# A change to a kernel

A Trainium2 kernel in Tile for eight cores. Each change is traced through the code before it is run; then its result is given, and at the end why.

## The inputs

From the reference program:

~~~python
D_MODEL = 2048
BATCH = 1
SEQ = 256
DEPTH = 1
MIX_WIDTH = D_MODEL
HEAD_DIM = 128
ATTN_WIDTH = MIX_WIDTH // 2
ATTN_HEADS = ATTN_WIDTH // HEAD_DIM
POOL_WIDTH = MIX_WIDTH - ATTN_WIDTH
POOL_WINDOWS = (2, 4, 8, 16)
POOL_GROUPS = len(POOL_WINDOWS)
POOL_GROUP_WIDTH = POOL_WIDTH // POOL_GROUPS
IN_WIDTH = 3 * ATTN_WIDTH + POOL_WIDTH
MOBA_BLOCK = 256
MOBA_TOPK = 3
Q_CHUNK = 64
REL_BUCKETS = 32
REL_MAX_DIST = 1024
D_FF = 256 * ((8 * D_MODEL // 3 + 255) // 256)
CONV_WIDTH = 3
EPS = 1e-6
NEG = -1e30
kernel_name = 'hybrid_moba_pool_convffn'
_drawn_inputs = setup_float32
def setup_float32(seed: int = 0) -> dict:
    key = jax.random.key(0)
    ks = jax.random.split(key, 16)
    f32 = jnp.float32
    nrm = lambda k, shape, s: jax.random.normal(k, shape, f32) * s
    return {
        'x': nrm(ks[0], (BATCH, SEQ, D_MODEL), 1.0),
        'attn_norm_g': 1.0 + nrm(ks[1], (DEPTH, D_MODEL), 0.02),
        'w_in': nrm(ks[2], (DEPTH, D_MODEL, IN_WIDTH), D_MODEL ** -0.5),
        'q_norm_g': 1.0 + nrm(ks[3], (DEPTH, HEAD_DIM), 0.02),
        'k_norm_g': 1.0 + nrm(ks[4], (DEPTH, HEAD_DIM), 0.02),
        'rel_bias': nrm(ks[5], (ATTN_HEADS, REL_BUCKETS), 0.5),
        'pool_w': nrm(ks[6], (DEPTH, POOL_GROUPS, POOL_GROUP_WIDTH, POOL_GROUP_WIDTH), POOL_GROUP_WIDTH ** -0.5),
        'pool_scale': 1.0 + nrm(ks[7], (DEPTH, POOL_WIDTH), 0.1),
        'w_out': nrm(ks[8], (DEPTH, MIX_WIDTH, D_MODEL), MIX_WIDTH ** -0.5),
        'ffn_norm_g': 1.0 + nrm(ks[9], (DEPTH, D_MODEL), 0.02),
        'w_up': nrm(ks[10], (DEPTH, D_MODEL, 2 * D_FF), D_MODEL ** -0.5),
        'conv_w': nrm(ks[11], (DEPTH, CONV_WIDTH, 2 * D_FF), CONV_WIDTH ** -0.5),
        'conv_b': nrm(ks[12], (DEPTH, 2 * D_FF), 0.01),
        'w_down': nrm(ks[13], (DEPTH, D_FF, D_MODEL), D_FF ** -0.5),
    }
def setup_float32(seed=0):
    import zlib
    import numpy as np
    out = dict(_drawn_inputs(seed))
    spreads = {}
    factors = {'attn_norm_g': 4.403, 'q_norm_g': 8.0, 'k_norm_g': 8.0, 'ffn_norm_g': 4.177, 'conv_b': 8.0}
    for name, (base, spread) in spreads.items():
        noise = np.random.default_rng([zlib.crc32(name.encode()), seed]).standard_normal(out[name].shape)
        drawn = base * np.exp(spread * noise) if base else spread * noise
        out[name] = __import__('jax').numpy.asarray(drawn.astype(out[name].dtype))
    for name, factor in factors.items():
        out[name] = (out[name] * factor).astype(out[name].dtype)
    return out
def setup_inputs():
    return {k: jnp.asarray(v).astype(jnp.bfloat16) for k, v in setup_float32(0).items()}
~~~

## The kernel

This version passes the check below.

~~~python
import numpy as np
import ml_dtypes
from concourse import mybir, bass
from concourse.masks import make_identity
ACT = mybir.ActivationFunctionType
ALU = mybir.AluOpType
AX = mybir.AxisListType
BF = mybir.dt.bfloat16
F32 = mybir.dt.float32
F16 = mybir.dt.float16
EPS = 1e-6
D = 2048
FF = 5632
FC = 704
NEG = -1e30
BUCKET_STARTS = list(range(17)) + [21, 27, 35, 46, 59, 77, 99, 128, 166, 216]
def input_shard_spec():
    return {}
def bucket_table():
    tab = np.zeros((33, 384), np.float32)
    for m in range(384):
        dist = 255 - m
        if dist < 0:
            tab[32, m] = 1.0
        else:
            tab[sum(1 for s in BUCKET_STARTS if s <= dist) - 1, m] = 1.0
    return tab.astype(ml_dtypes.bfloat16)
def pool_table():
    tab = np.zeros((4, 256, 256), np.float32)
    for g, w in enumerate((2, 4, 8, 16)):
        for t in range(256):
            lo = max(t + 1 - w, 0)
            tab[g, lo:t + 1, t] = 1.0 / (t + 1 - lo)
            tab[g, t, t] -= 1.0
    return tab.reshape(4 * 256, 256).astype(ml_dtypes.bfloat16)
def kernel(tc, ins, outs):
    nc = tc.nc
    out = outs[0]
    x, w_in, w_out, w_up, w_down = ins["x"], ins["w_in"], ins["w_out"], ins["w_up"], ins["w_down"]
    onehot_d = nc.inline_tensor(bucket_table(), name="bucket_onehot")
    pool_d = nc.inline_tensor(pool_table(), name="pool_mix")
    pid = nc.sync.partition_id()
    grp = pid // 2
    from contextlib import ExitStack
    with ExitStack() as es:
        sb = es.enter_context(tc.sbuf_pool(name="sbuf", bufs=1))
        wk = es.enter_context(tc.sbuf_pool(name="work", bufs=2))
        pp = es.enter_context(tc.psum_pool(name="ps", bufs=1))
        dp = es.enter_context(tc.tile_pool(name="dram", bufs=1, space=bass.MemoryType.DRAM))
        es.enter_context(tc.manual_schedule(engines={
            mybir.EngineType.PE, mybir.EngineType.Activation, mybir.EngineType.DVE,
            mybir.EngineType.Pool, mybir.EngineType.SP}))
        g_pool = sb.tile([128, 8, 256], BF, name="g_pool")
        g_attn = sb.tile([128, 8, 256], BF, name="g_attn")
        g_h = [sb.tile([128, 8, 256], BF, name=f"g_h{m}") for m in range(2)]
        g_ss = sb.tile([128, 256], BF, name="g_ss")
        g_act = [sb.tile([128, 8, 256], BF, name=f"g_act{i}") for i in range(5)]
        g_acth = sb.tile([64, 8, 256], BF, name="g_acth")
        g_out = [sb.tile([128, 8, 256], BF, name=f"g_out{t}") for t in range(2)]
        shared = [g_pool, g_attn, *g_h, g_ss, *g_act, g_acth, *g_out]
        cc = es.enter_context(tc.collective(
            replica_groups=[list(range(8))], shared_outs=[t[:] for t in shared], sems=len(shared)))
        sems = iter(cc.sems)
        def gather(dst, src, pattern="R p f -> S p R f"):
            s = next(sems)
            inc = cc.remote_dma_broadcast_einops(dst[:], src[:], remote_sem=s, repeat=pattern)
            cc.wait_inc(s, inc, acquire=[dst[:]])
        def after(dma, ins):
            tc.add_manual_dep(dma.ins, ins.ins.name, mybir.DependencyInfo(
                mybir.DependencyClass.Sync, mybir.DependencyReason.DATA), reason="load order")
        V, A, T, sp, gp = nc.vector, nc.scalar, nc.tensor, nc.sync, nc.gpsimd
        zero = sb.tile([128, 512], BF, name="zero")
        V.memset(zero[:], 0.0)
        def keep_warm(n, bank):
            pw_ = pp.tile([128, 512], F32, name="pwarm", tag=bank)
            for _ in range(n):
                T.matmul(pw_[:], zero[:, 0:128], zero[:], start=True, stop=True)
        keep_warm(10, "b0")
        grow = sb.tile([16, 128], BF, name="grow")
        gp.dma_start(out=grow[:], in_=ins["attn_norm_g"][0].rearrange("(k p) -> k p", p=128))
        ident = sb.tile([128, 128], BF, name="ident")
        make_identity(nc, ident[:])
        onehot = sb.tile([33, 384], BF, name="onehot")
        gp.dma_start(out=onehot[:], in_=onehot_d[:, :])
        gpid = gp.partition_id()
        ggrp = gpid // 2
        idh = sb.tile([128, 128], F16, name="idh")
        V.tensor_copy(idh[:], ident[:])
        relc = sb.tile([33, 1], BF, name="relc")
        V.memset(relc[:], NEG)
        eps = sb.tile([128, 1], F32, name="eps")
        V.memset(eps[:], EPS)
        warm = sb.tile([128, 1], F32, name="warm")
        A.activation(warm[:], eps[:], ACT.Sqrt)
        ones = sb.tile([128, 128], BF, name="ones")
        V.memset(ones[:], 1.0)
        rows = sb.tile([5, 128], BF, name="rows")
        gp.dma_start(out=rows[0:1, :], in_=ins["q_norm_g"][:, :])
        gp.dma_start(out=rows[1:2, :], in_=ins["k_norm_g"][:, :])
        rv = sb.tile([128, 3], BF, name="rv")
        pb = pp.tile([128, 3], F32, name="pb", tag="b7")
        psg = pp.tile([128, 16], BF, name="psg", tag="b2")
        T.transpose(psg[:], grow[:], ident[0:16, 0:16])
        xs = [sb.tile([128, D], BF, name=f"x{t}") for t in range(2)]
        for t in range(2):
            for c in range(0, D, 1024):
                sp.dma_start(out=xs[t][:, c:c + 1024], in_=x[0, t * 128:(t + 1) * 128, c:c + 1024])
        sp.dma_start(out=relc[0:32, :], in_=ins["rel_bias"][bass.ds(pid, 1), :].rearrange("a (p f) -> (a p) f", f=1))
        xT = sb.tile([128, 16, 256], F16, name="xT")
        ssx = sb.tile([128, 2, 3], F32, name="ssx")
        rms = sb.tile([128, 2], F32, name="rms")
        rinv = sb.tile([128, 2], F32, name="rinv")
        rbf = sb.tile([128, 2], BF, name="rbf")
        fix = sb.tile([128, 2], F32, name="fix")
        rx = sb.tile([128, 2], F32, name="rx")
        epsx = sb.tile([128, 2], F32, name="epsx")
        diag = [sb.tile([128, 128], BF, name=f"diag{t}") for t in range(2)]
        junk = sb.tile([128, 1024], BF, name="junk")
        junk2 = sb.tile([128, 512], BF, name="junk2")
        gT = sb.tile([128, 16], F32, name="gT")
        col = sb.tile([128, 52], F32, name="col")
        def squares(t):
            A.activation(junk[:], xs[t][:, 0:1024], ACT.Square, accum_out=ssx[:, t, 0:1])
            V.scalar_tensor_tensor(junk2[:], xs[t][:, 1024:1536], 1.0, xs[t][:, 1024:1536],
                                   op0=ALU.mult, op1=ALU.mult, accum_out=ssx[:, t, 1:2])
            A.activation(junk[:, 0:512], xs[t][:, 1536:D], ACT.Square, accum_out=ssx[:, t, 2:3])
        def make_diag(t):
            V.tensor_reduce(rms[:, t:t + 1], ssx[:, t, :], axis=AX.X, op=ALU.add)
            A.activation(rms[:, t:t + 1], rms[:, t:t + 1], ACT.Sqrt, bias=eps[:], scale=1.0 / D)
            V.reciprocal(rinv[:, t:t + 1], rms[:, t:t + 1])
            V.tensor_scalar(diag[t][:], ident[:], rinv[:, t:t + 1], None, op0=ALU.mult)
        pts = {}
        PT_BANK = (3, 4, 5, 6, 2, 7, 3, 5)
        def xpose(t, js):
            for j in js:
                pt = pts[t, j] = pp.tile([128, 4, 128], F32, name="pt", tag=f"b{PT_BANK[4 * t + j]}")
                for k in range(4):
                    T.matmul(pt[:, k, :], xs[t][:, (4 * j + k) * 128:(4 * j + k + 1) * 128], diag[t][:],
                             start=k == 0, stop=k == 3)
        def xevac(t, j, eng):
            pt, k0 = pts[t, j], 4 * j
            if eng == "V":
                V.tensor_tensor(xT[:, k0:k0 + 4, t * 128:(t + 1) * 128], pt[:],
                                gT[:, k0:k0 + 4].unsqueeze(2).to_broadcast([128, 4, 128]), op=ALU.mult)
            else:
                for k in range(4):
                    A.activation(xT[:, k0 + k, t * 128:(t + 1) * 128], pt[:, k, :], ACT.Identity,
                                 scale=gT[:, k0 + k:k0 + k + 1])
        pqk = [pp.tile([128, 256], F32, name=f"pqk{t}", tag=f"b{t}") for t in range(2)]
        def proj(t, ks):
            for k in ks:
                T.matmul(pqk[t][:], xT[:, k, t * 128:(t + 1) * 128], wA[:, k, 0:256], start=k == 0, stop=k == 15)
        for c in range(3):
            T.matmul(pb[:, c:c + 1], onehot[:, c * 128:(c + 1) * 128], relc[:], start=c == 0, stop=c == 2)
        squares(0)
        make_diag(0)
        V.tensor_copy(gT[:], psg[:])
        rv_done = V.tensor_copy(rv[:], pb[:])
        strip = dp.tile([1, 384], BF, name="strip")
        strip_done = gp.dma_start(out=strip[0].rearrange("(c p) -> p c", p=128), in_=rv[:])
        gp.dma_start(out=rows[2:3, :], in_=ins["pool_scale"][:, bass.ds(gpid * 128, 128)])
        gp.dma_start(out=rows[3:5, :], in_=ins["ffn_norm_g"][0:1, bass.ds(gpid * 256, 256)].rearrange("a (j c) -> (a j) c", c=128))
        flip = sb.tile([128, 128], BF, name="flip")
        gp.memset(flip[:], 0.0)
        gp.affine_select(out=flip[:], in_=flip[:], compare_op=ALU.not_equal, fill=1.0, base=-127,
                         pattern=[[1, 128]], channel_multiplier=1)
        bias = sb.tile([128, 256], BF, name="bias")
        strip_r = strip[:, :].rearrange("a f -> (a f)")
        gp.dma_start(out=bias[:], in_=bass.AP(strip_r.tensor, strip_r.offset, [[1, 128], [1, 256]]))
        pm = sb.tile([128, 2, 256], BF, name="pm")
        gp.dma_start(out=pm[:], in_=pool_d[bass.ds(ggrp * 256, 256), :].rearrange("(k p) t -> p k t", p=128))
        pw = sb.tile([128, 2, 128], BF, name="pw")
        gp.dma_start(out=pw[:], in_=ins["pool_w"][0].rearrange("g (k p) d -> p (g k) d", p=128)[:, bass.ds(ggrp * 2, 2), bass.ds(gpid % 2 * 128, 128)])
        crow = sb.tile([4, 2, FC], BF, name="crow")
        gp.dma_start(out=crow[0:3, :, :], in_=ins["conv_w"][0].rearrange("i (h f) -> i h f", h=2)[:, :, bass.ds(gpid * FC, FC)])
        gp.dma_start(out=crow[3:4, :, :], in_=ins["conv_b"].rearrange("i (h f) -> i h f", h=2)[:, :, bass.ds(gpid * FC, FC)])
        blk = sb.tile([128, 16], BF, name="blk")
        gp.memset(blk[:], 1.0)
        gp.affine_select(out=blk[:], in_=blk[:], compare_op=ALU.is_ge, fill=0.0, base=0,
                         pattern=[[-8, 16]], channel_multiplier=1)
        gp.affine_select(out=blk[:], in_=blk[:], compare_op=ALU.is_ge, fill=0.0, base=7,
                         pattern=[[8, 16]], channel_multiplier=-1)
        ub = [sb.tile([128, 2, 258], BF, name=f"ub{i}") for i in range(2)]
        for i in range(2):
            gp.memset(ub[i][:, :, 0:2], 0.0)
        wA = sb.tile([128, 16, 640], BF, name="wA")
        wiv = w_in[0].rearrange("(k p) c -> p k c", p=128)
        held = {}
        for k, n in ((0, 4), (4, 4), (8, 4), (12, 2), (14, 2)):
            for s in range(2):
                held[s, k] = sp.dma_start(out=wA[:, k:k + n, s * 128:(s + 1) * 128],
                                          in_=wiv[:, k:k + n, bass.ds(s * 1024 + pid * 128, 128)])
        for k in range(0, 16, 4):
            held[3, k] = sp.dma_start(out=wA[:, k:k + 4, 384:640], in_=wiv[:, k:k + 4, bass.ds(3072 + grp * 256, 256)])
        for k in range(0, 16, 4):
            sp.dma_start(out=wA[:, k:k + 4, 256:384], in_=wiv[:, k:k + 4, bass.ds(2048 + pid * 128, 128)])
        after(held[0, 8], rv_done)
        after(held[3, 4], strip_done)
        xmy = sb.tile([128, 2, 256], BF, name="xmy")
        sp.dma_start(out=xmy[:], in_=x[0].rearrange("(t p) c -> p t c", p=128)[:, :, bass.ds(pid * 256, 256)])
        wO = sb.tile([128, 16, 256], BF, name="wO")
        wov = w_out[0].rearrange("(k p) c -> p k c", p=128)
        for k in (8, 12, 0, 4):
            sp.dma_start(out=wO[:, k:k + 4, :], in_=wov[:, k:k + 4, bass.ds(pid * 256, 256)])
        wU = sb.tile([128, 2, 8, 2 * FC], BF, name="wU")
        wuv = w_up[0].rearrange("(R m p) c -> p m R c", m=2, p=128)
        wUh = sb.tile([128, 2, 8, 128], BF, name="wUh")
        def load_up(c0, cn, m):
            return [sp.dma_start(out=wU[:, m, r:r + 4, h_ * FC + c0:h_ * FC + c0 + cn],
                                 in_=wuv[:, m, r:r + 4, bass.ds(base + pid * FC + c0, cn)])
                    for h_, base in enumerate((0, FF)) for r in range(0, 8, 4)]
        upA0 = load_up(384, 320, 0)
        upA1 = load_up(384, 320, 1)
        upB0 = load_up(0, 384, 0)
        upB1 = load_up(0, 384, 1)
        wD = sb.tile([128, 5, 8, 256], BF, name="wD")
        wDh = sb.tile([64, 8, 256], BF, name="wDh")
        wdv = w_down[0].rearrange("(R q) c -> q R c", q=FC)
        for i in (3, 4, 5, 0, 1, 2):
            if i == 5:
                sp.dma_start(out=wDh[:], in_=wdv[640:704, :, bass.ds(pid * 256, 256)])
                continue
            for r in range(0, 8, 4):
                sp.dma_start(out=wD[:, i, r:r + 4, :], in_=wdv[i * 128:(i + 1) * 128, r:r + 4, bass.ds(pid * 256, 256)])
        xpose(0, range(4))
        squares(1)
        xevac(0, 0, "V")
        make_diag(1)
        xevac(0, 1, "A")
        xevac(0, 2, "V")
        xevac(0, 3, "A")
        proj(0, range(0, 4))
        xpose(1, range(4))
        xevac(1, 0, "V")
        xevac(1, 1, "V")
        xevac(1, 3, "A")
        xevac(1, 2, "V")
        V.tensor_copy(rbf[:], rinv[:])
        V.tensor_tensor(fix[:], rbf[:], rms[:], op=ALU.mult)
        V.reciprocal(rx[:], fix[:])
        V.tensor_tensor(fix[:], fix[:], fix[:], op=ALU.mult)
        V.tensor_scalar(epsx[:], fix[:], EPS, None, op0=ALU.mult)
        proj(0, range(4, 12))
        proj(1, range(0, 12))
        prow = pp.tile([128, 8], BF, name="prow", tag="b3")
        T.transpose(prow[:, 0:5], rows[:], ident[0:5, 0:5])
        V.tensor_copy(col[:, 0:5], prow[:, 0:5])
        V.tensor_scalar(col[:, 0:1], col[:, 0:1], 128.0 ** -0.5, None, op0=ALU.mult)
        for k in (12, 14):
            for t in range(2):
                proj(t, range(k, k + 2))
        def cwc(h_, j, i):
            c = 8 + 4 * (h_ * 5 + j) + i if j < 5 else 48 + i
            return col[:, c:c + 1]
        def cbc(h_, j):
            return cwc(h_, j, 3)
        ppp = [pp.tile([128, 256], F32, name=f"ppp{t}", tag=("b2", "b7")[t]) for t in range(2)]
        def pool_proj(t, ks):
            for k in ks:
                T.matmul(ppp[t][:], xT[:, k, t * 128:(t + 1) * 128], wA[:, k, 384:640], start=k == 0, stop=k == 15)
        qk = sb.tile([128, 2, 2, 128], F16, name="qk")
        vs = sb.tile([128, 2, 128], BF, name="vs")
        ssq = sb.tile([128, 2, 2], F32, name="ssq")
        rqk = sb.tile([128, 2, 2], F32, name="rqk")
        qkT = sb.tile([128, 2, 256], F16, name="qkT")
        pqt = [pp.tile([128, 2, 128], F16, name=f"pqt{t}", tag=("b3", "b6")[t]) for t in range(2)]
        pS = [pp.tile([128, 128 * (t + 1)], F32, name=f"pS{t}", tag=f"b{4 + t}") for t in range(2)]
        P = [sb.tile([128, 128 * (t + 1)], BF, name=f"P{t}") for t in range(2)]
        mx = sb.tile([128, 2], F32, name="mx")
        sm = sb.tile([128, 2], F32, name="sm")
        pPT = [pp.tile([128, 1 + t, 128], BF, name=f"pPT{t}", tag=f"b{t}") for t in range(2)]
        PT = [sb.tile([128, 1 + t, 128], BF, name=f"PT{t}") for t in range(2)]
        paT = [pp.tile([128, 128], F32, name=f"paT{t}", tag=f"b{3 + t}") for t in range(2)]
        aT = sb.tile([128, 256], BF, name="aT")
        ps_ = [sb.tile([128, 256], BF, name=f"p{t}") for t in range(2)]
        pv = pp.tile([128, 2, 128], F32, name="pv", tag="b6")
        pmx = [pp.tile([128, 256], F32, name=f"pmx{c}", tag=("b2", "b7")[c]) for c in range(2)]
        mxT = sb.tile([128, 2, 256], BF, name="mxT")
        pmt = pp.tile([128, 256], F32, name="pmt", tag="b5")
        mT = sb.tile([128, 256], BF, name="mT")
        def v_proj(ks):
            for t in range(2):
                for k in ks:
                    T.matmul(pv[:, t, :], xT[:, k, t * 128:(t + 1) * 128], wA[:, k, 256:384],
                             start=k == 0 and t == 0, stop=k == 15 and t == 1)
        def bias_add(t):
            w = 128 * (t + 1)
            T.matmul(pS[t][:], flip[:], bias[:, 256 - w:256], start=True, stop=False)
        def qk_xpose(t):
            for j in range(2):
                T.transpose(pqt[t][:, j, :], qk[:, t, j, :], idh[:])
            V.tensor_tensor(qkT[:, :, t * 128:(t + 1) * 128], pqt[t][:],
                            col[:, 0:2].unsqueeze(2).to_broadcast([128, 2, 128]), op=ALU.mult)
        def score(t):
            w = 128 * (t + 1)
            T.matmul(pS[t][:], qkT[:, 0, t * 128:(t + 1) * 128], qkT[:, 1, 0:w], start=False, stop=True)
            V.tensor_reduce(mx[:, t:t + 1], pS[t][:], axis=AX.X, op=ALU.max, negate=True)
            A.activation(P[t][:], pS[t][:], ACT.Exp, bias=mx[:, t:t + 1], accum_out=sm[:, t:t + 1])
        def p_xpose(t):
            V.reciprocal(sm[:, t:t + 1], sm[:, t:t + 1])
            V.tensor_scalar(P[t][:], P[t][:], sm[:, t:t + 1], None, op0=ALU.mult)
            for j in range(t + 1):
                T.transpose(pPT[t][:, j, :], P[t][:, j * 128:(j + 1) * 128], ident[:])
            A.copy(PT[t][:], pPT[t][:])
        for t in range(2):
            for j in range(2):
                A.activation(junk[:, 0:128], pqk[t][:, j * 128:(j + 1) * 128], ACT.Square, accum_out=ssq[:, t, j:j + 1])
            A.activation(rqk[:, t, :], ssq[:, t, :], ACT.Sqrt, bias=epsx[:, t:t + 1], scale=1.0 / 128)
            V.reciprocal(rqk[:, t, :], rqk[:, t, :])
            V.tensor_tensor(qk[:, t, :, :], pqk[t][:].rearrange("p (j d) -> p j d", j=2),
                            rqk[:, t, :].unsqueeze(2).to_broadcast([128, 2, 128]), op=ALU.mult)
        A.activation(warm[:], eps[:], ACT.Exp)
        pool_proj(0, range(0, 4))
        pool_proj(1, range(0, 4))
        qk_xpose(0)
        pool_proj(0, range(4, 8))
        qk_xpose(1)
        bias_add(0)
        bias_add(1)
        pool_proj(1, range(4, 8))
        score(0)
        pool_proj(0, range(8, 12))
        score(1)
        pool_proj(1, range(8, 12))
        p_xpose(0)
        pool_proj(0, range(12, 16))
        p_xpose(1)
        pool_proj(1, range(12, 16))
        A.activation(ps_[0][:], ppp[0][:], ACT.Identity, scale=rx[:, 0:1])
        V.tensor_scalar(ps_[1][:], ppp[1][:], rx[:, 1:2], None, op0=ALU.mult)
        v_proj(range(0, 4))
        v_proj(range(4, 8))
        for c in range(2):
            T.matmul(pmx[c][:], ps_[0][:, c * 128:(c + 1) * 128], pm[:, 0, :], start=True, stop=False)
            T.matmul(pmx[c][:, 128:256], ps_[1][:, c * 128:(c + 1) * 128], pm[:, 1, 128:256], start=False, stop=True)
        A.copy(mxT[:, 0, :], pmx[0][:])
        V.tensor_copy(mxT[:, 1, :], pmx[1][:])
        v_proj(range(8, 12))
        for c in range(2):
            T.matmul(pmt[:], pw[:, c, :], mxT[:, c, :], start=c == 0, stop=c == 1)
        mT_done = V.tensor_scalar(mT[:], pmt[:], col[:, 2:3], None, op0=ALU.mult)
        gather(g_pool, mT)
        v_proj(range(12, 16))
        keep_warm(2, "b0")
        A.activation(vs[:, 0, :], pv[:, 0, :], ACT.Identity, scale=rx[:, 0:1])
        V.tensor_scalar(vs[:, 1, :], pv[:, 1, :], rx[:, 1:2], None, op0=ALU.mult)
        for t in range(2):
            for j in range(t + 1):
                T.matmul(paT[t][:], vs[:, j, :], PT[t][:, j, :], start=j == 0, stop=j == t)
        A.copy(aT[:, 0:128], paT[0][:])
        aT_done = V.tensor_copy(aT[:, 128:256], paT[1][:])
        gather(g_attn, aT)
        A.activation(warm[:], eps[:], ACT.Sqrt)
        after(upA0[2], aT_done)
        pcr = pp.tile([128, 64], BF, name="pcr", tag="b0")
        for h_ in range(2):
            for j in range(5):
                c = 8 + 4 * (h_ * 5 + j)
                T.transpose(pcr[:, c:c + 4], crow[:, h_, j * 128:(j + 1) * 128], ident[0:4, 0:4])
            T.transpose(pcr[h_ * 64:h_ * 64 + 64, 48:52], crow[:, h_, 640:704], ident[0:4, 0:4])
        V.tensor_copy(col[:, 8:52], pcr[:, 8:52])
        keep_warm(2, "b1")
        px = [pp.tile([128, 256], F32, name=f"px{m}", tag=f"b{6 + m}") for m in range(2)]
        hs = [sb.tile([128, 256], BF, name=f"hs{m}") for m in range(2)]
        x1b = [sb.tile([128, 256], BF, name=f"x1b{m}") for m in range(2)]
        sq = [sb.tile([128, 256], BF, name=f"sq{m}") for m in range(2)]
        for m in range(2):
            for t in range(2):
                T.matmul(px[m][:, t * 128:(t + 1) * 128], xmy[:, t, m * 128:(m + 1) * 128], ident[:], start=t == 0, stop=False)
        for m in range(2):
            for r in range(8):
                T.matmul(px[m][:], wO[:, 8 + r, m * 128:(m + 1) * 128], g_pool[:, r, :], start=False, stop=False)
            if m == 0:
                keep_warm(2, "b1")
            for r in range(8):
                T.matmul(px[m][:], wO[:, r, m * 128:(m + 1) * 128], g_attn[:, r, :], start=False, stop=r == 7)
            hs_done = V.tensor_scalar(hs[m][:], px[m][:], col[:, 3 + m:4 + m], None, op0=ALU.mult)
            gather(g_h[m], hs[m])
            A.activation(sq[m][:], px[m][:], ACT.Square)
        pss = pp.tile([16, 256], F32, name="pss", tag="b6")
        for m in range(2):
            A.copy(x1b[m][:], px[m][:])
        for m in range(2):
            T.matmul(pss[:], blk[:], sq[m][:], start=m == 0, stop=m == 1)
        ssp = sb.tile([16, 256], BF, name="ssp")
        V.tensor_copy(ssp[:], pss[:])
        gather(g_ss, ssp, "R p f -> S (R p) f")
        after(upA1[0], hs_done)
        def half_cols(m):
            for h_ in range(2):
                V.tensor_copy(wUh[:, m, :, h_ * 64:h_ * 64 + 64], wU[:, m, :, h_ * FC + 640:h_ * FC + 704])
        pu = [pp.tile([128, 2, 256], F32, name=f"pu{i}", tag=f"b{i}") for i in range(6)]
        def up(i, m, hs_=(0, 1)):
            for h_ in hs_ if i < 5 else (0,):
                for r in range(8):
                    wt = wU[:, m, r, h_ * FC + i * 128:h_ * FC + (i + 1) * 128] if i < 5 else wUh[:, m, r, :]
                    T.matmul(pu[i][:, h_, :], wt, g_h[m][:, r, :], start=m == 0 and r == 0 and h_ == 0,
                             stop=m == 1 and r == 7 and (h_ == 1 or i == 5))
        r2 = sb.tile([128, 256], F32, name="r2")
        act = [sb.tile([128, 256], BF, name=f"act{i}") for i in range(5)] + [sb.tile([64, 256], BF, name="acth")]
        def finish(q, i):
            nh = 2 if i < 5 else 1
            u = ub[q % 2]
            V.tensor_tensor(u[:, 0:nh, 2:258], pu[i][:, 0:nh, :], r2[:].unsqueeze(1).to_broadcast([128, nh, 256]), op=ALU.mult)
            y = wk.tile([128, 2, 256], BF, name="y", tag="y")
            z = wk.tile([128, 2, 256], BF, name="z", tag="z")
            for h_ in range(nh):
                A.activation(y[:, h_, :], u[:, h_, 2:258], ACT.Identity, bias=cbc(h_, i), scale=cwc(h_, i, 2))
                A.activation(z[:, h_, :], u[:, h_, 1:257], ACT.Identity, scale=cwc(h_, i, 1))
                V.scalar_tensor_tensor(y[:, h_, :], u[:, h_, 0:256], cwc(h_, i, 0), y[:, h_, :], op0=ALU.mult, op1=ALU.add)
                V.tensor_tensor(y[:, h_, :], y[:, h_, :], z[:, h_, :], op=ALU.add)
            sg = wk.tile([128, 256], BF, name="sg", tag="sg")
            if i < 5:
                A.activation(sg[:], y[:, 0, :], ACT.Silu)
                V.tensor_tensor(act[i][:], sg[:], y[:, 1, :], op=ALU.mult)
                gather(g_act[i], act[i])
            else:
                yv = wk.tile([64, 256], BF, name="yv", tag="yv")
                A.copy(yv[:], y[64:128, 0, :])
                A.activation(sg[0:64, :], y[0:64, 0, :], ACT.Silu)
                V.tensor_tensor(act[5][:], sg[0:64, :], yv[:], op=ALU.mult)
                gather(g_acth, act[5])
        half_cols(0)
        up(3, 0, (0,))
        up(4, 0, (0,))
        up(3, 0, (1,))
        up(4, 0, (1,))
        up(5, 0)
        pssb = pp.tile([128, 256], F32, name="pssb", tag="b7")
        T.matmul(pssb[:], ones[:], g_ss[:], start=True, stop=True)
        A.activation(r2[:], pssb[:], ACT.Sqrt, bias=eps[:], scale=1.0 / D)
        V.reciprocal(r2[:], r2[:])
        A.activation(warm[:], eps[:], ACT.Silu)
        half_cols(1)
        up(3, 1)
        finish(0, 3)
        up(4, 1)
        finish(1, 4)
        up(5, 1)
        finish(2, 5)
        up(0, 0)
        up(1, 0)
        up(0, 1)
        finish(3, 0)
        up(2, 0)
        up(1, 1)
        finish(4, 1)
        up(2, 1)
        finish(5, 2)
        po = [pp.tile([128, 256], F32, name=f"po{t}", tag=f"b{6 + t}") for t in range(2)]
        ob = [sb.tile([128, 256], BF, name=f"ob{t}") for t in range(2)]
        def down(t, tiles):
            ts_ = slice(t * 128, (t + 1) * 128)
            for i in tiles:
                for r in range(8):
                    lhs, rhs = (g_act[i][:, r, ts_], wD[:, i, r, :]) if i < 5 else (g_acth[:, r, ts_], wDh[:, r, :])
                    T.matmul(po[t][:], lhs, rhs, start=False, stop=i == 2 and r == 7)
        for t in range(2):
            for m in range(2):
                T.matmul(po[t][:, m * 128:(m + 1) * 128], x1b[m][:, t * 128:(t + 1) * 128], ident[:], start=m == 0, stop=False)
        down(0, (3, 4))
        down(1, (3, 4))
        down(0, (5,))
        down(1, (5,))
        down(0, (0, 1, 2))
        down(1, (0, 1, 2))
        for t in range(2):
            ob_done = V.tensor_copy(ob[t][:], po[t][:])
            gather(g_out[t], ob[t])
        for t in range(2):
            st = sp.dma_start(out=out[0, t * 128:(t + 1) * 128, :], in_=g_out[t][:].rearrange("p r c -> p (r c)"))
            if t == 0:
                after(st, ob_done)
~~~

## The check

Each version is built for the chip and then run in the instruction-level simulator with its race detector on. The run must end, and the outputs must be finite and agree with the reference within bounds. A version can fail by a data race, a semaphore race, a deadlock, NaN or inf, wrong values, a read of memory that it has not written, or a refusal by the build. The simulator fills memory that was never written with NaN and refuses most reads of bytes that still belong to an earlier tile. Tile gives a tile its slot at its first write; tiles of one tag take their slots in the order in which the code first writes them, while other ready work may be reordered; a deadlock over slots is found when the kernel is built.

## Change 1, to the kernel above

~~~diff
--- before.py
+++ after.py
@@ -130,7 +130,7 @@
             V.reciprocal(rinv[:, t:t + 1], rms[:, t:t + 1])
             V.tensor_scalar(diag[t][:], ident[:], rinv[:, t:t + 1], None, op0=ALU.mult)
         pts = {}
-        PT_BANK = (3, 4, 5, 6, 2, 7, 3, 5)
+        PT_BANK = (3, 4, 5, 6, 0, 1, 3, 5)
         def xpose(t, js):
             for j in js:
                 pt = pts[t, j] = pp.tile([128, 4, 128], F32, name="pt", tag=f"b{PT_BANK[4 * t + j]}")
@@ -146,12 +146,15 @@
                 for k in range(4):
                     A.activation(xT[:, k0 + k, t * 128:(t + 1) * 128], pt[:, k, :], ACT.Identity,
                                  scale=gT[:, k0 + k:k0 + k + 1])
-        pqk = [pp.tile([128, 256], F32, name=f"pqk{t}", tag=f"b{t}") for t in range(2)]
         def proj(t, ks):
             for k in ks:
                 T.matmul(pqk[t][:], xT[:, k, t * 128:(t + 1) * 128], wA[:, k, 0:256], start=k == 0, stop=k == 15)
         for c in range(3):
             T.matmul(pb[:, c:c + 1], onehot[:, c * 128:(c + 1) * 128], relc[:], start=c == 0, stop=c == 2)
+        ppp = [pp.tile([128, 256], F32, name=f"ppp{t}", tag=("b2", "b7")[t]) for t in range(2)]
+        def pool_proj(t, ks):
+            for k in ks:
+                T.matmul(ppp[t][:], xT[:, k, t * 128:(t + 1) * 128], wA[:, k, 384:640], start=k == 0, stop=k == 15)
         squares(0)
         make_diag(0)
         V.tensor_copy(gT[:], psg[:])
@@ -186,16 +189,16 @@
         wA = sb.tile([128, 16, 640], BF, name="wA")
         wiv = w_in[0].rearrange("(k p) c -> p k c", p=128)
         held = {}
+        for k in range(0, 16, 4):
+            held[3, k] = sp.dma_start(out=wA[:, k:k + 4, 384:640], in_=wiv[:, k:k + 4, bass.ds(3072 + grp * 256, 256)])
         for k, n in ((0, 4), (4, 4), (8, 4), (12, 2), (14, 2)):
             for s in range(2):
                 held[s, k] = sp.dma_start(out=wA[:, k:k + n, s * 128:(s + 1) * 128],
                                           in_=wiv[:, k:k + n, bass.ds(s * 1024 + pid * 128, 128)])
         for k in range(0, 16, 4):
-            held[3, k] = sp.dma_start(out=wA[:, k:k + 4, 384:640], in_=wiv[:, k:k + 4, bass.ds(3072 + grp * 256, 256)])
-        for k in range(0, 16, 4):
             sp.dma_start(out=wA[:, k:k + 4, 256:384], in_=wiv[:, k:k + 4, bass.ds(2048 + pid * 128, 128)])
-        after(held[0, 8], rv_done)
-        after(held[3, 4], strip_done)
+        after(held[3, 12], rv_done)
+        after(held[0, 4], strip_done)
         xmy = sb.tile([128, 2, 256], BF, name="xmy")
         sp.dma_start(out=xmy[:], in_=x[0].rearrange("(t p) c -> p t c", p=128)[:, :, bass.ds(pid * 256, 256)])
         wO = sb.tile([128, 16, 256], BF, name="wO")
@@ -229,7 +232,7 @@
         xevac(0, 1, "A")
         xevac(0, 2, "V")
         xevac(0, 3, "A")
-        proj(0, range(0, 4))
+        pool_proj(0, range(0, 4))
         xpose(1, range(4))
         xevac(1, 0, "V")
         xevac(1, 1, "V")
@@ -240,24 +243,40 @@
         V.reciprocal(rx[:], fix[:])
         V.tensor_tensor(fix[:], fix[:], fix[:], op=ALU.mult)
         V.tensor_scalar(epsx[:], fix[:], EPS, None, op0=ALU.mult)
-        proj(0, range(4, 12))
-        proj(1, range(0, 12))
+        ps_ = [sb.tile([128, 256], BF, name=f"p{t}") for t in range(2)]
+        pmx = [pp.tile([128, 256], F32, name=f"pmx{c}", tag=("b4", "b6")[c]) for c in range(2)]
+        mxT = sb.tile([128, 2, 256], BF, name="mxT")
+        pmt = pp.tile([128, 256], F32, name="pmt", tag="b5")
+        mT = sb.tile([128, 256], BF, name="mT")
+        pool_proj(0, range(4, 16))
+        A.activation(ps_[0][:], ppp[0][:], ACT.Identity, scale=rx[:, 0:1])
+        pool_proj(1, range(0, 16))
+        A.activation(ps_[1][:], ppp[1][:], ACT.Identity, scale=rx[:, 1:2])
         prow = pp.tile([128, 8], BF, name="prow", tag="b3")
         T.transpose(prow[:, 0:5], rows[:], ident[0:5, 0:5])
         V.tensor_copy(col[:, 0:5], prow[:, 0:5])
         V.tensor_scalar(col[:, 0:1], col[:, 0:1], 128.0 ** -0.5, None, op0=ALU.mult)
-        for k in (12, 14):
-            for t in range(2):
-                proj(t, range(k, k + 2))
+        pqk = [pp.tile([128, 256], F32, name=f"pqk{t}", tag=f"b{t}") for t in range(2)]
+        proj(0, range(0, 4))
+        proj(1, range(0, 4))
+        for c in range(2):
+            T.matmul(pmx[c][:], ps_[0][:, c * 128:(c + 1) * 128], pm[:, 0, :], start=True, stop=False)
+            T.matmul(pmx[c][:, 128:256], ps_[1][:, c * 128:(c + 1) * 128], pm[:, 1, 128:256], start=False, stop=True)
+        A.copy(mxT[:, 0, :], pmx[0][:])
+        V.tensor_copy(mxT[:, 1, :], pmx[1][:])
+        proj(0, range(4, 8))
+        proj(1, range(4, 8))
+        for c in range(2):
+            T.matmul(pmt[:], pw[:, c, :], mxT[:, c, :], start=c == 0, stop=c == 1)
+        V.tensor_scalar(mT[:], pmt[:], col[:, 2:3], None, op0=ALU.mult)
+        gather(g_pool, mT)
+        for t in range(2):
+            proj(t, range(8, 16))
         def cwc(h_, j, i):
             c = 8 + 4 * (h_ * 5 + j) + i if j < 5 else 48 + i
             return col[:, c:c + 1]
         def cbc(h_, j):
             return cwc(h_, j, 3)
-        ppp = [pp.tile([128, 256], F32, name=f"ppp{t}", tag=("b2", "b7")[t]) for t in range(2)]
-        def pool_proj(t, ks):
-            for k in ks:
-                T.matmul(ppp[t][:], xT[:, k, t * 128:(t + 1) * 128], wA[:, k, 384:640], start=k == 0, stop=k == 15)
         qk = sb.tile([128, 2, 2, 128], F16, name="qk")
         vs = sb.tile([128, 2, 128], BF, name="vs")
         ssq = sb.tile([128, 2, 2], F32, name="ssq")
@@ -272,17 +291,10 @@
         PT = [sb.tile([128, 1 + t, 128], BF, name=f"PT{t}") for t in range(2)]
         paT = [pp.tile([128, 128], F32, name=f"paT{t}", tag=f"b{3 + t}") for t in range(2)]
         aT = sb.tile([128, 256], BF, name="aT")
-        ps_ = [sb.tile([128, 256], BF, name=f"p{t}") for t in range(2)]
-        pv = pp.tile([128, 2, 128], F32, name="pv", tag="b6")
-        pmx = [pp.tile([128, 256], F32, name=f"pmx{c}", tag=("b2", "b7")[c]) for c in range(2)]
-        mxT = sb.tile([128, 2, 256], BF, name="mxT")
-        pmt = pp.tile([128, 256], F32, name="pmt", tag="b5")
-        mT = sb.tile([128, 256], BF, name="mT")
-        def v_proj(ks):
-            for t in range(2):
-                for k in ks:
-                    T.matmul(pv[:, t, :], xT[:, k, t * 128:(t + 1) * 128], wA[:, k, 256:384],
-                             start=k == 0 and t == 0, stop=k == 15 and t == 1)
+        pv = [pp.tile([128, 128], F32, name=f"pv{t}", tag=("b2", "b7")[t]) for t in range(2)]
+        def v_proj(t, ks):
+            for k in ks:
+                T.matmul(pv[t][:], xT[:, k, t * 128:(t + 1) * 128], wA[:, k, 256:384], start=k == 0, stop=k == 15)
         def bias_add(t):
             w = 128 * (t + 1)
             T.matmul(pS[t][:], flip[:], bias[:, 256 - w:256], start=True, stop=False)
@@ -310,40 +322,21 @@
             V.tensor_tensor(qk[:, t, :, :], pqk[t][:].rearrange("p (j d) -> p j d", j=2),
                             rqk[:, t, :].unsqueeze(2).to_broadcast([128, 2, 128]), op=ALU.mult)
         A.activation(warm[:], eps[:], ACT.Exp)
-        pool_proj(0, range(0, 4))
-        pool_proj(1, range(0, 4))
-        qk_xpose(0)
-        pool_proj(0, range(4, 8))
-        qk_xpose(1)
         bias_add(0)
         bias_add(1)
-        pool_proj(1, range(4, 8))
+        v_proj(0, range(0, 12))
+        qk_xpose(0)
+        v_proj(0, range(12, 16))
+        qk_xpose(1)
         score(0)
-        pool_proj(0, range(8, 12))
         score(1)
-        pool_proj(1, range(8, 12))
+        A.activation(vs[:, 0, :], pv[0][:], ACT.Identity, scale=rx[:, 0:1])
+        v_proj(1, range(0, 16))
+        V.tensor_scalar(vs[:, 1, :], pv[1][:], rx[:, 1:2], None, op0=ALU.mult)
         p_xpose(0)
-        pool_proj(0, range(12, 16))
+        keep_warm(2, "b6")
         p_xpose(1)
-        pool_proj(1, range(12, 16))
-        A.activation(ps_[0][:], ppp[0][:], ACT.Identity, scale=rx[:, 0:1])
-        V.tensor_scalar(ps_[1][:], ppp[1][:], rx[:, 1:2], None, op0=ALU.mult)
-        v_proj(range(0, 4))
-        v_proj(range(4, 8))
-        for c in range(2):
-            T.matmul(pmx[c][:], ps_[0][:, c * 128:(c + 1) * 128], pm[:, 0, :], start=True, stop=False)
-            T.matmul(pmx[c][:, 128:256], ps_[1][:, c * 128:(c + 1) * 128], pm[:, 1, 128:256], start=False, stop=True)
-        A.copy(mxT[:, 0, :], pmx[0][:])
-        V.tensor_copy(mxT[:, 1, :], pmx[1][:])
-        v_proj(range(8, 12))
-        for c in range(2):
-            T.matmul(pmt[:], pw[:, c, :], mxT[:, c, :], start=c == 0, stop=c == 1)
-        mT_done = V.tensor_scalar(mT[:], pmt[:], col[:, 2:3], None, op0=ALU.mult)
-        gather(g_pool, mT)
-        v_proj(range(12, 16))
-        keep_warm(2, "b0")
-        A.activation(vs[:, 0, :], pv[:, 0, :], ACT.Identity, scale=rx[:, 0:1])
-        V.tensor_scalar(vs[:, 1, :], pv[:, 1, :], rx[:, 1:2], None, op0=ALU.mult)
+        keep_warm(1, "b6")
         for t in range(2):
             for j in range(t + 1):
                 T.matmul(paT[t][:], vs[:, j, :], PT[t][:, j, :], start=j == 0, stop=j == t)
@@ -380,11 +373,6 @@
         pss = pp.tile([16, 256], F32, name="pss", tag="b6")
         for m in range(2):
             A.copy(x1b[m][:], px[m][:])
-        for m in range(2):
-            T.matmul(pss[:], blk[:], sq[m][:], start=m == 0, stop=m == 1)
-        ssp = sb.tile([16, 256], BF, name="ssp")
-        V.tensor_copy(ssp[:], pss[:])
-        gather(g_ss, ssp, "R p f -> S (R p) f")
         after(upA1[0], hs_done)
         def half_cols(m):
             for h_ in range(2):
@@ -420,9 +408,14 @@
                 A.activation(sg[0:64, :], y[0:64, 0, :], ACT.Silu)
                 V.tensor_tensor(act[5][:], sg[0:64, :], yv[:], op=ALU.mult)
                 gather(g_acth, act[5])
+        up(3, 0, (0,))
+        for m in range(2):
+            T.matmul(pss[:], blk[:], sq[m][:], start=m == 0, stop=m == 1)
+        ssp = sb.tile([16, 256], BF, name="ssp")
+        V.tensor_copy(ssp[:], pss[:])
+        gather(g_ss, ssp, "R p f -> S (R p) f")
+        up(4, 0, (0,))
         half_cols(0)
-        up(3, 0, (0,))
-        up(4, 0, (0,))
         up(3, 0, (1,))
         up(4, 0, (1,))
         up(5, 0)
~~~

### Trace

1. The hunks in order.
   - `PT_BANK`: the t=1 tiles j=0,1 move from b2,b7 to b0,b1.
   - The `pqk` allocation moves down; `ppp` (b2,b7) and `pool_proj` move up.
   - Loads of `wA[:, :, 384:640]` go first on SP. The `after` edges now target `held[3, 12]` and `held[0, 4]`.
   - The first projection is pool; `ps_`, `pmx` (now b4,b6), `mxT`, `pmt` (b5), `mT` and `gather(g_pool, mT)` run early. Projection q,k follows.
   - `pv` becomes two tiles on b2,b7.
   - The score phase is reordered, and `keep_warm` goes on b6 instead of b0.
   - `pss`, `ssp` and `gather(g_ss, ...)` move behind `up(3, 0, (0,))`; `half_cols(0)` moves behind `up(4, 0, (0,))`.

2. Names. `proj` uses `pqk` as a closure variable; its first call, `proj(0, range(0, 4))`, now stands after `pqk = [...]`. `pool_proj` is first called after `ppp`. The keys `held[3, 12]` and `held[0, 4]` exist, since `range(0, 16, 4)` gives 12 and the tuple list has (4, 4). `mT_done` disappears and no printed line uses it. `up`, `half_cols` and `pss` are all defined above their new calls. No name is missing.

3. Do the new load edges close a cycle? SP order is x, relc, `held[3,0..12]`, then q,k. `held[3,12]` waits for `rv_done`, which needs `pb`. That needs `onehot` (Pool DMA), `relc` (earlier on SP), and on DVE the instructions of `squares(0)` and `make_diag(0)`, fed by x loads earlier on SP. On PE the `pb` matmuls precede every `xpose`. `held[0,4]` waits for `strip_done`, a Pool DMA that needs `rv` and only earlier Pool work. Nothing there needs `wA`, so neither edge can loop back.

4. Bank chains, by first write, with each predecessor's last reader.
   - b0: pwarm, pt(1,0), pqk0, pPT0, pcr, pu0. pt(1,0) is read by `xevac(1, 0, "V")`, before pqk0 in the code. pqk0 is read by the Square activations and the `qk` multiply, both before pPT0.
   - b1: pt(1,1), pqk1, pPT1, pwarm, pu1. `xevac(1, 1, "V")` frees the first; `qk` t=1 frees the second; `A.copy(PT[1])` frees the third.
   - b2: psg, ppp0, pv0, pu2. psg is read by `V.tensor_copy(gT[:], psg[:])`, ahead of the first pool_proj. ppp0 is read by `A.activation(ps_[0][:], ...)`, ahead of `v_proj(0, ...)`.
   - b7: pb, ppp1, pv1, px1, pssb, po1. pb is freed by `rv_done`, ppp1 by the `ps_[1]` activation, pv1 by `vs[:, 1, :]`.
   - b3: pt(0,0), pt(1,2), prow, pqt0, paT0, pu3. Each reader precedes the next writer.
   - b4: pt(0,1), pmx0, pS0, paT1, pu4. pmx0 is read by `A.copy(mxT[:, 0, :], ...)`, before `bias_add(0)`.
   - b5: pt(0,2), pt(1,3), pmt, pS1, pu5. pmt is read by the `mT` scale, before `bias_add(1)`.
   - b6: pt(0,3), pmx1, pqt1, pwarm, pwarm, px0, pss, po0. pqt1 is read by the `qkT` multiply of `qk_xpose(1)`, before `keep_warm(2, "b6")`.
   No writer precedes, in code order, a reader that it must follow.

5. Could the per-engine orders still cross in the score phase? PE: bias_add 0,1; v_proj(0, 0–11); qk_xpose(0); v_proj(0, 12–15); qk_xpose(1); score 0,1; v_proj(1); P transposes 0; warm; P transposes 1; warm; paT. DVE: qk, qkT 0, qkT 1, mx 0, mx 1, vs 1, sm/P 0, sm/P 1, aT. ACT: squares, Exp warm, Exp 0, Exp 1, vs 0, PT 0, PT 1, aT. vs 1 waits for v_proj(1), which waits only for b7 and xT. P 0 waits for Exp 0, which is issued before vs 0 on ACT. Every wait among these three engines points backward in one common code order, so a cycle among them has nowhere to start.

6. Same question early on. PE: xpose 0, pool_proj(0, 0–3), xpose 1, pool_proj(0, 4–15), pool_proj(1, 0–15), prow, proj, pmx, proj, pmt, proj. pool_proj(0, 0) needs `xT` blocks 0–3 from `xevac(0, 0, "V")`, on DVE before `make_diag(1)`. xpose 1 into b0 waits only for the warm-up matmuls there. The last trip, pool_proj(1) at k=15, needs `xevac(1, 3, "A")`, issued on ACT before `ps_[0]`. That holds.

7. First writes before reads. `rx` is written by `V.reciprocal(rx[:], fix[:])`, before the `ps_` activations. `col[:, 2:3]` comes from prow; `rows[2:3]` is filled by a Pool DMA, and the prow copy precedes the `mT` scale. `pm` and `pw` are loaded by Pool DMAs that are traced above. v_proj at k=15 reads `wA[:, 12:16, 256:384]`, still loaded by the last loop. Nothing is read blank.

8. Accumulation flags. ppp, pqk and pv now each have one bank and one group, k=0 starting and k=15 stopping. A start clears the bits of its whole bank on the 32-partition quadrants its output touches, as the Trainium skill states on its PSUM page; could an interleaved group suffer? While pS0 and pS1 stay open between bias_add and score, the other PE writes go to b2, b3 and b6. The pqk groups, interrupted by pmx (b4,b6) and pmt (b5), sit on b0,b1. pmx0 starts over all 256 columns, then adds t=1 to columns 128–255, as the pooling table needs. px0 after pwarm on b6 begins with `start=t == 0`, which clears the stale bits; t=1 then overwrites its clear columns. The sums survive.

9. Bank conflicts. ACT reads ppp0 on b2 while PE writes ppp1 on b7; ACT reads pv0 on b2 while PE writes pv1 on b7. The two halves of v no longer share a bank. The skill's PSUM page says that different banks run clean. Each shared bank passes from one tile to the next only through a tile release.

10. Gathers. The sequence of `next(sems)` is unchanged: g_pool, g_attn, g_h 0, g_h 1, g_ss, then the activations, then g_out 0 and g_out 1. g_pool is sent once `mT` is done; nothing else writes `g_pool`. Which engine issues and waits is not printed. SP cannot be the issuer: `after(upA1[0], hs_done)` holds SP loads traced earlier than the gathers that hs needs. On any other engine, the gather's position follows its producer in code order, on all eight cores alike.

11. The late g_ss. `up(3, 0, (0,))` needs g_h 0, upA0[0..1] and b3; none depends on g_ss. Then pss takes b6 after px0's readers hs 0, sq 0 and x1b 0, all earlier. DVE runs ssp before `half_cols(0)`; wUh is needed first by `up(5, 0)`, after it. `pssb` reads `g_ss` after `up(5, 0)`. upA1[0] waits for hs m=1, which needs no up product. Group pu3 stays open on b3 while pss starts on b6. This closes too.

12. Operands and values. The ps_1 scale moves from DVE to ACT Identity with a [128,1] scale, the form used already for ps_0; ACT may read PSUM and write SBUF. No SBUF tile grows. The arithmetic is the same otherwise: ppp and pv scaled by rx, pool mixing, q,k norms with epsx.

13. Weighing. No fault was found. The riskiest new access is the reuse of b0/b1 by pt(1,0) and pt(1,1) ahead of pqk; `xevac(1, 0, "V")` and `xevac(1, 1, "V")`, both before `proj`, close it. The remaining doubt is the unprinted wait inside the gather. The forecast is a pass.

Verdict before the run: it passes the check (chance of passing: 88 in 100).

### Result

The version passed the check.

## Why change 1 passed

A near version deadlocked:

~~~text
concourse.bass_interp.DeadlockException: Deadlock detected!
Tile pt_327 (needed by I-328, InstMatmult from kernel.py::138) is waiting for a slot of tag 'b2' of pool 'ps' (bufs=1); all of that tag's slots are held by ppp0_192.
If the tiles on a line above must be live at the same time, raise bufs= for their tag or give some of them another tag.
Core 0, ins I-259, InstDMACopy from kernel.py::213 deadlocked waiting for instruction I-542, InstTensorCopy from kernel.py::344 to complete in instruction I-259
Core 0, ins I-260, InstDMACopy from kernel.py::213 deadlocked waiting for instruction I-259, InstDMACopy from kernel.py::213 to start in instruction I-260
[cut]
~~~

From that version to this one:

~~~diff
--- before.py
+++ after.py
@@ -131,5 +131,5 @@
             V.tensor_scalar(diag[t][:], ident[:], rinv[:, t:t + 1], None, op0=ALU.mult)
         pts = {}
-        PT_BANK = (3, 4, 5, 6, 2, 7, 3, 5)
+        PT_BANK = (3, 4, 5, 6, 0, 1, 3, 5)
         def xpose(t, js):
             for j in js:
@@ -147,5 +147,4 @@
                     A.activation(xT[:, k0 + k, t * 128:(t + 1) * 128], pt[:, k, :], ACT.Identity,
                                  scale=gT[:, k0 + k:k0 + k + 1])
-        pqk = [pp.tile([128, 256], F32, name=f"pqk{t}", tag=f"b{t}") for t in range(2)]
         def proj(t, ks):
             for k in ks:
@@ -258,4 +257,5 @@
         V.tensor_copy(col[:, 0:5], prow[:, 0:5])
         V.tensor_scalar(col[:, 0:1], col[:, 0:1], 128.0 ** -0.5, None, op0=ALU.mult)
+        pqk = [pp.tile([128, 256], F32, name=f"pqk{t}", tag=f"b{t}") for t in range(2)]
         proj(0, range(0, 4))
         proj(1, range(0, 4))
~~~

The weak point is tag b2. Pool projection now runs first: `pool_proj(0, range(0, 4))` stands before `xpose(1, range(4))`, and `ppp` sits on `("b2", "b7")`. The pool has `bufs=1`, and a tile takes its slot at its first write, in code order for one tag (the rule stated with the check). ppp0 therefore takes b2 there. It gives b2 back only after `A.activation(ps_[0][:], ppp[0][:], ...)`, which needs `pool_proj(0, range(4, 16))`, written after `xpose(1, range(4))`.

In the near version `PT_BANK` still put the first t=1 tile on b2. The message names the pair: pt_327 waits for a slot of 'b2', held by ppp0_192. PE is under `tc.manual_schedule`, so the later projection matmuls that would free ppp0 stand behind that transpose. The waiting DMA lines, I-259 on I-542 and I-260 on I-259, are likely consequences of the stopped chain.

`PT_BANK = (3, 4, 5, 6, 0, 1, 3, 5)` keeps this version right. On b0 the transpose follows only the warm-up tile, on b1 nothing, and `xevac(1, 0, "V")` and `xevac(1, 1, "V")` empty both before `proj(0, range(0, 4))` writes pqk. The other t=1 tile that moved stood on b7 in the old list, ahead of ppp1's first write, and the message does not name it.

On a chip. No chip run of this version is shown, and a pass in the simulator leaves that open.

The trace in hindsight. The forecast was right. Step 4 decided it: its b2 chain "psg, ppp0, pv0, pu2" holds no `pt` tile, and its b0 and b1 chains show the new places emptied before pqk. It did not spell out the b2 cycle that the move avoids.

Step 1: "go first on SP" is false; the four x loads and the `relc` load precede them, as step 3 lists. Step 4: the b1 chain "pPT1, pwarm, pu1" lacks one tile; `keep_warm(2, "b1")` is called twice. Step 5: "waits only for b7 and xT" omits `wA[:, k, 256:384]`. Step 6: "waits only for the warm-up matmuls there" holds for the bank alone; those matmuls also need `diag[1]`, from `make_diag(1)`.

Step 10 left open which engine waits, and step 13 called the wait unprinted, though `cc.wait_inc(s, inc, acquire=[dst[:]])` is printed; by the tools' settled rule `cc.wait_inc` by default executes nothing and holds no engine, and this core's later reads and writes of `dst` wait for the count. The pass settles that doubt for the simulator.

To carry over. When a projection is moved ahead of a later batch of transposes, list each single-slot PSUM tag in first-write order, and check that the tile holding it can be finished and read before the next tile of that tag is written on the same in-order engine.
